# A change to a kernel

A Trainium2 kernel in Tile for eight cores. Each change is traced through the code before it is run; then its result is given, and at the end why.

## The inputs

From the reference program:

~~~python
D_MODEL = 1024
BATCH = 1
SEQ = 2048
DEPTH = 1
GRID_W = 64
CTX_LEN = 256
N_FOURIER_GROUPS = 4
FOURIER_GROUP_DIM = 128
FOURIER_WIDTH = N_FOURIER_GROUPS * FOURIER_GROUP_DIM
NA_HEADS = 8
HEAD_DIM = 64
NA_WIDTH = NA_HEADS * HEAD_DIM
IN_WIDTH = FOURIER_WIDTH + 3 * NA_WIDTH
WIN_ROWS = 8
WIN_COLS = 16
N_BRANCHES = 2
D_FF = 4 * D_MODEL
ROPE_THETA = 10000.0
NORM_EPS = 1e-6
N_MOD = 6
kernel_name = "hybrid_fourier_natten_dit_block"
_drawn_inputs = setup_float32
def setup_float32(seed: int = 0) -> dict:
    key = jax.random.key(0)
    ks = jax.random.split(key, 20)
    nrm = lambda k, shape, s: jax.random.normal(k, shape, jnp.float32) * s
    return {
        "x": nrm(ks[0], (BATCH, SEQ, D_MODEL), 1.0),
        "c": nrm(ks[1], (BATCH, D_MODEL), 1.0),
        "ctx": nrm(ks[2], (BATCH, CTX_LEN, D_MODEL), 1.0),
        "c_ctx": nrm(ks[3], (D_MODEL,), 1.0),
        "w_ada": nrm(ks[4], (DEPTH, D_MODEL, N_MOD * D_MODEL), D_MODEL ** -0.5),
        "b_ada": nrm(ks[5], (DEPTH, N_MOD * D_MODEL), 0.02),
        "norm1_g": 1.0 + nrm(ks[6], (DEPTH, D_MODEL), 0.02),
        "norm2_g": 1.0 + nrm(ks[7], (DEPTH, D_MODEL), 0.02),
        "w_in": nrm(ks[8], (DEPTH, D_MODEL, IN_WIDTH), D_MODEL ** -0.5),
        "q_norm_g": 1.0 + nrm(ks[9], (DEPTH, HEAD_DIM), 0.02),
        "k_norm_g": 1.0 + nrm(ks[10], (DEPTH, HEAD_DIM), 0.02),
        "rpb": nrm(ks[11], (DEPTH, NA_HEADS, 2 * WIN_ROWS - 1, 2 * WIN_COLS - 1), 0.1),
        "w_branch_gate": nrm(ks[12], (DEPTH, D_MODEL, N_BRANCHES * D_MODEL), D_MODEL ** -0.5),
        "w_fourier_out": nrm(ks[13], (DEPTH, FOURIER_WIDTH, D_MODEL), FOURIER_WIDTH ** -0.5),
        "w_attn_out": nrm(ks[14], (DEPTH, NA_WIDTH, D_MODEL), NA_WIDTH ** -0.5),
        "w_out": nrm(ks[15], (DEPTH, D_MODEL, D_MODEL), D_MODEL ** -0.5),
        "w_mlp1": nrm(ks[16], (DEPTH, D_MODEL, D_FF), D_MODEL ** -0.5),
        "w_mlp2": nrm(ks[17], (DEPTH, D_FF, D_MODEL), D_FF ** -0.5),
    }
def setup_float32(seed=0):
    import zlib
    import numpy as np
    out = dict(_drawn_inputs(seed))
    spreads = {}
    factors = {'norm1_g': 8.0, 'norm2_g': 3.38, 'q_norm_g': 8.0, 'k_norm_g': 8.0, 'rpb': 8.0}
    for name, (base, spread) in spreads.items():
        noise = np.random.default_rng([zlib.crc32(name.encode()), seed]).standard_normal(out[name].shape)
        drawn = base * np.exp(spread * noise) if base else spread * noise
        out[name] = __import__('jax').numpy.asarray(drawn.astype(out[name].dtype))
    for name, factor in factors.items():
        out[name] = (out[name] * factor).astype(out[name].dtype)
    return out
def setup_inputs():
    return {k: jnp.asarray(v).astype(jnp.bfloat16) for k, v in setup_float32(0).items()}
~~~

## The kernel

This version passes the check below. Parts that the changes do not touch are left out, as marked.

~~~python
import numpy as np
import concourse.bass as bass
from concourse import mybir
BF = mybir.dt.bfloat16
F16 = mybir.dt.float16
F32 = mybir.dt.float32
ALU = mybir.AluOpType
# ... lines 8 to 13 stand in the diff
        "ctx": (None, eight, None),
        "rpb": (None, eight, None, None),
    }
def _tables():
    p = np.arange(128)
    ident = np.eye(128, dtype=np.float16)
    block = (p[:, None] // 16 == p[None, :] // 16).astype(np.float16)
    d = np.arange(128)[:, None]
    rt = np.concatenate(
# ... lines 23 to 33 left out
    inner = np.where(row_ok[:, :, None] & col_ok[:, None, :], 0.0, -30000.0).reshape(128, 576)
# ... lines 35 to 44 left out
    rope = np.zeros((8, 128, 4, 256), np.float16)
# ... lines 46 to 50 left out
    sel = np.zeros((4, 4, 2), np.float16)
    for m in range(4):
        sel[m, m] = 1.0
    flip = np.zeros((128, 128), np.float16)
    flip[p, a * 64 + 63 - c] = 1.0
    return consts, masks, cs_t, rope, sel.reshape(4, 8), flip
def kernel(tc, ins, outs):
    nc = tc.nc
    consts_np, masks_np, cs_np, rope_np, sel_np, flip_np = _tables()
    t_consts = nc.inline_tensor(consts_np, name="t_consts")
    t_masks = nc.inline_tensor(masks_np, name="t_masks")
    t_cs = nc.inline_tensor(cs_np, name="t_cs")
    t_rope = nc.inline_tensor(rope_np, name="t_rope")
    t_sel = nc.inline_tensor(sel_np, name="t_sel")
    t_flip = nc.inline_tensor(flip_np, name="t_flip")
    w_in = ins["w_in"][0].rearrange("(k p) n -> p k n", p=128)
    w_gate = ins["w_branch_gate"][0].rearrange("(k p) n -> p k n", p=128)
    w_fo = ins["w_fourier_out"][0].rearrange("(k p) n -> p k n", p=128)
    w_ao = ins["w_attn_out"][0].rearrange("(k p) n -> p k n", p=128)
    w_out = ins["w_out"][0].rearrange("(k p) n -> p k n", p=128)
    w_1 = ins["w_mlp1"][0].rearrange("(k p) n -> p k n", p=128)
    w_2 = ins["w_mlp2"][0].rearrange("(k p) n -> p k n", p=128)
    w_ada = ins["w_ada"][0].rearrange("(p k) n -> p k n", k=8)
    b_ada = ins["b_ada"]
    out = outs[0][0].rearrange("(t r p) n -> p r t n", r=8, t=2)
    with (
# ... lines 77 to 83 stand in the diff
            cnt[0] += 1
            return pool.tile(shape, dt, name=f"{name}_{cnt[0]}", offset=int(off * KB))
        def mm(shape, dt=F32):
            return pp.tile(shape, dt, name="mm", tag="mm", bufs=3)
        def big(shape, dt=F32):
            return pp.tile(shape, dt, name="big", tag="big", bufs=2)
        def aux(shape, dt=F32):
            return pp.tile(shape, dt, name="aux", tag="aux", bufs=1)
# ... lines 92 to 96 left out
        chain = []
        def load(dst, src, behind=None):
            d = nc.sync.dma_start(out=dst, in_=src)
            if behind is not None:
                after(d, behind, "the exchange goes first")
            elif len(chain) >= 2:
                after(d, chain[-2], "short DMA queue")
            chain.append(d)
            return d
        xt = S("xt", [128, 2, 1024], BF, 160)
        hxT = S("hxT", [128, 8, 288], F16, 164)
        qT = S("qT", [64, 8, 256], F16, 168.5)
        kT = S("kT", [64, 8, 288], F16, 172.5)
        vT = S("vT", [64, 8, 288], F16, 177)
        th = S("th", [128, 16, 256], F16, 181.5)
        cst = S("cst", [128, 512], F16, 189.5)
        ident, block, rtab, ones = (cst[:, 128 * i : 128 * i + 128] for i in range(4))
        msk = S("msk", [128, 640], F16, 190.5)
        colmask, inner = msk[:, 0:64], msk[:, 64:640]
# ... lines 116 to 123 left out
        gn = S("gn", [128, 16], F32, sm + 0.5625)
        gqk = S("gqk", [128, 16], F32, sm + 0.625)
        modA = S("modA", [128, 16], F32, sm + 0.6875)
        st = S("st", [128, 16], F32, sm + 0.75)
        sel = S("sel", [4, 8], F16, sm + 0.8125)
        bT = S("bT", [2, 128], BF, sm + 0.875)
        bT2 = S("bT2", [4, 128], BF, 61.25)
        cT = S("cT", [128, 2, 8], BF, sm + 1.125)
        cE = S("cE", [128, 2, 8], F32, sm + 1.1875)
        epsb = S("epsb", [128, 2], F32, sm + 1.25)
        nmx = S("nmx", [128, 16], F32, sm + 1.3125)
# ... lines 135 to 166 stand in the diff
            replica_groups=GROUPS,
            shared_outs=[ad1all[:], ad2all[:], kT[:], vT[:], qT[:], pall[:], yrecv[:]],
            sems=7,
        ) as cc:
            s_ad1, s_ad2, s_k, s_q, s_v, s_p, s_y = cc.sems
            nc.scalar.activation(out=cE[:], in_=cT[:], func=AF.Exp, scale=-1.0)
            nc.vector.tensor_scalar(out=cE[:], in0=cE[:], scalar1=1.0, scalar2=None, op0=ALU.add)
            nc.vector.reciprocal(out=cE[:], in_=cE[:])
            nc.vector.tensor_tensor(
                out=sT[:].rearrange("p k c -> p c k"), in0=cE[:], in1=cT[:], op=ALU.mult
            )
            pa = aux([128, 4])
            for m in range(2):
# ... lines 180 to 184 left out
                nc.tensor.matmul(o, lhsT=bT[:], rhs=sel[0:2, 2 * m : 2 * m + 2], start=False, stop=True)
            nc.vector.tensor_copy(ad1[:], pa[:])
            n = cc.remote_dma_broadcast_einops(
                ad1all[:].rearrange("p r m c -> p r (m c)"), ad1[:], remote_sem=s_ad1, repeat="R p f -> S p R f"
# ... lines 189 to 204 stand in the diff
                )
                nc.scalar.activation(out=st[0:pn, a:b], in_=st[0:pn, a:b], func=AF.Exp, scale=-0.5)
            for t in range(2):
                nc.vector.tensor_scalar(
# ... lines 209 to 232 stand in the diff
                nc.vector.scalar_tensor_tensor(
# ... lines 234 to 295 stand in the diff
                for j in range(4):
                    nc.tensor.matmul(pss[:], lhsT=block, rhs=sqk[:, j], start=j == 0, stop=j == 3)
                lnv = S("lnv", [128, nt], F32, 138)
                rst = S("rst", [128, nt], F16, 139.25 if w else 140)
                nc.scalar.activation(out=lnv[:], in_=pss[:], func=AF.Ln, bias=epsb[:, 1:2])
                nc.scalar.activation(out=rst[:], in_=lnv[:], func=AF.Exp, scale=-0.5)
                T0, T1 = tabs[w]
                ro = S("ro", [128, 2, 2, nt], F16, 141 if w else 143.5)
                for hf, T in ((0, T0), (1, T1)):
                    m0 = S("m0", [128, 4, 256], F16, 146 + 2 * hf)
                    nc.vector.tensor_tensor(out=m0[:], in0=raw[:, :, 0:256], in1=T[:], op=ALU.mult)
                    mv = m0[:].rearrange("p (a b) t -> p a b t", b=2)
                    nc.vector.tensor_tensor(out=ro[:, :, hf, 0:256], in0=mv[:, :, 0], in1=mv[:, :, 1], op=ALU.add)
                if w:
                    for j in range(4):
                        nc.vector.tensor_scalar(
                            out=ro[:, j // 2, j % 2, 256:288], in0=raw[:, j, 256:288],
                            scalar1=gqk[:, 4 + j : 5 + j], scalar2=None, op0=ALU.mult,
                        )
                rv = ro[:].rearrange("p a b t -> p (a b) t")
                nc.vector.tensor_tensor(
                    out=rv, in0=rv, in1=rst[:].unsqueeze(1).to_broadcast([128, 4, nt]), op=ALU.mult
                )
                if w:
                    n = cc.remote_dma_broadcast_einops(kT[:], rv, remote_sem=s_k, rearrange=pat)
                    cc.wait_inc(s_k, n, acquire=[kT[:]])
                else:
                    n = cc.remote_dma_broadcast_einops(qT[:], rv, remote_sem=s_q, rearrange=pat)
                    cc.wait_inc(s_q, n, acquire=[qT[:]])
            fT = S("fT", [128, 4, 256], F16, 152.5)
            def four(g):
# ... lines 327 to 332 left out
                nc.scalar.copy(fT[:, g], ps[:])
            def gate(m):
                ps = mm([128, 256])
                for k in range(8):
                    nc.tensor.matmul(
                        ps[:], lhsT=wg[m // 4][:, k, 128 * (m % 4) : 128 * (m % 4) + 128], rhs=hxT[:, k, 0:256],
                        start=k == 0, stop=k == 7,
                    )
# ... lines 341 to 350 stand in the diff
            for t in range(2):
                ps = mm([128, 4, 128])
                for g in range(4):
                    nc.tensor.matmul(
                        ps[:, g], lhsT=fT[:, g].rearrange("p (m e) -> p e m", e=2)[:, t], rhs=rtab,
                        start=True, stop=True,
                    )
                nc.scalar.copy(pq[:, t, 0:260].rearrange("p (g l) -> p g l", g=4), ps[:, :, 0:65])
                nc.vector.tensor_copy(pq[:, t, 260:512].rearrange("p (g l) -> p g l", g=4), ps[:, :, 65:128])
# ... lines 360 to 384 stand in the diff
            load(wad2[:], w_ada[:, :, bass.ds(pid * 512 + 2048, 512)])
            load(bT2[:], b_ada[0:1, bass.ds(pid * 512 + 2048, 512)].rearrange("o (m n) -> (o m) n", m=4))
            ao = S("ao", [128, 4, 1024], BF, 136)
            load(ao[:], w_ao)
# ... lines 389 to 396 stand in the diff
                    ptb[:, h, 0:7].rearrange("p a b -> p (a b)"), lhsT=flip[:],
                    rhs=tbf[:, 7 * h : 7 * h + 7].rearrange("p a b -> p (a b)"), start=True, stop=True,
                )
            tb = S("tb", [128, 14, 64], F16, 20)
            nc.scalar.copy(tb[:].rearrange("p (h a) b -> p h a b", h=2), ptb[:, :, 0:7])
            bE = {}
            for e, (t, i0) in enumerate(((0, 6), (1, 4), (14, 2), (15, 0))):
                bE[t] = S("bE", [128, 768], F16, 1.75 + 1.5 * e)
                nc.vector.memset(bE[t][:, 512:768], 0.0)
                nc.vector.tensor_tensor(
                    out=bE[t][:, 0:512].rearrange("p (a b) -> p a b", a=8), in0=tb[:, i0 : i0 + 8],
# ... lines 408 to 417 stand in the diff
            for u in range(16):
                nc.tensor.transpose(
                    pv[:, u], vT[:, u % 8, 128 * (u // 8) : 128 * (u // 8) + 128], ident[0:64, 0:64]
                )
            vc = S("vc", [64, 8, 32], F16, 36)
            nc.vector.tensor_copy(vc[:], vT[:, :, 256:288])
            for u in range(2):
                nc.tensor.transpose(
                    pv2[:, u], vc[:, 4 * u : 4 * u + 4].rearrange("d r t -> d (r t)"), ident[0:64, 0:64]
# ... lines 427 to 495 stand in the diff
                    out=yout[:, t], in0=pys[:, t % 8], scalar1=rsum[:, 16 + t : 17 + t], scalar2=None, op0=ALU.mult
                )
            eo = [S("eo", [128, 512], F16, 29 + e) for e in range(2)]
            yfT = S("yfT", [128, 4, 256], F16, 32)
            def seq(e):
                ps = mm([128, 512])
                for h, (c0, c1) in enumerate(((0, 260), (260, 512))):
                    for r in range(8):
                        nc.tensor.matmul(
                            ps[:, c0:c1], lhsT=csb[:, r, e, h], rhs=pall[:, r, e, c0:c1], start=r == 0, stop=r == 7
# ... lines 506 to 521 left out
            def flip_y(t, yf):
                pt = mm([128, 4, 128], F16)
# ... lines 524 to 527 left out
            def merge_f(m):
                ps = mm([128, 256])
                for k in range(4):
                    nc.tensor.matmul(
                        ps[:], lhsT=fo[:, k, 128 * m : 128 * m + 128], rhs=yfT[:, k], start=k == 0, stop=k == 3
                    )
                nc.vector.scalar_tensor_tensor(
                    out=uf[:, m], in0=th[:, m], scalar=1.0, in1=ps[:], op0=ALU.add, op1=ALU.mult
                )
            def ada2():
                pa = mm([128, 8])
                for m in range(4):
# ... lines 540 to 544 left out
                    nc.tensor.matmul(o, lhsT=bT2[:], rhs=sel[:, 2 * m : 2 * m + 2], start=False, stop=True)
                nc.vector.tensor_copy(ad2[:], pa[:].rearrange("p (m c) -> p m c", c=2)[:, :, 0])
                n = cc.remote_dma_broadcast_einops(
                    ad2all[:].rearrange("p m (h f) -> p (m h) f", h=2), ad2[:], remote_sem=s_ad2,
# ... lines 549 to 555 stand in the diff
            fill[8].append(lambda: yfs.update({0: spread(0), 1: spread(1)}))
# ... lines 557 to 590 stand in the diff
                        out=dg[:, w, k], in0=ident, scalar1=ad2all[:, col, k : k + 1], scalar2=f, op0=ALU.mult,
                        op1=ALU.mult,
                    )
                for h in range(2):
                    ps = mm([128, 512])
                    nc.tensor.matmul(
                        ps[:], lhsT=ones, rhs=dg[:, w, 4 * h : 4 * h + 4].rearrange("p a b -> p (a b)"),
# ... lines 598 to 607 left out
            for t in range(2):
                pt = mm([128, 4, 128], F16)
# ... lines 610 to 615 left out
        for m in range(8):
# ... lines 617 to 622 left out
            nc.vector.scalar_tensor_tensor(
                out=ua[:], in0=th[:, 8 + m], scalar=1.0, in1=ps[:], op0=ALU.add, op1=ALU.mult
            )
            nc.vector.tensor_tensor(out=mg[:, m], in0=uf[:, m], in1=ua[:], op=ALU.add)
# ... lines 627 to 637 stand in the diff
            ps = mm([128, nt])
            for k in range(8):
                nc.tensor.matmul(
                    ps[:], lhsT=w1[m // 4][:, k, 128 * (m % 4) : 128 * (m % 4) + 128], rhs=h2T[:, k, t0:t1],
                    start=k == 0, stop=k == 7,
                )
            rl = S("rl", [128, 256], BF, 186.5 + 0.5 * (m % 2))
            nc.scalar.activation(out=rl[:, 0:nt], in_=ps[:], func=AF.Relu)
            nc.vector.tensor_tensor(out=aT[m // 8][:, m % 8, t0:t1], in0=rl[:, 0:nt], in1=rl[:, 0:nt], op=ALU.mult)
        def wout(t):
            for h in range(2):
# ... lines 649 to 657 left out
                sq = S("sq2", [128, 512], F16, 180.5 + h)
# ... lines 659 to 671 left out
        def flip_x(t, xh2):
            pt = aux([128, 8, 128], F16)
            for k in range(8):
                nc.tensor.transpose(pt[:, k], xh2[:, 128 * k : 128 * k + 128], ident)
            for k in range(8):
                if k % 2:
                    nc.scalar.activation(
                        out=h2T[:, k, 128 * t : 128 * t + 128], in_=pt[:, k], func=AF.Identity,
                        scale=mod2[:, k : k + 1], bias=ad2all[:, 1, k : k + 1],
                    )
                else:
                    nc.vector.tensor_scalar(
# ... lines 684 to 717 stand in the diff
~~~

## The check

Each version is built for the chip and then run in the instruction-level simulator with its race detector on. The run must end, and the outputs must be finite and agree with the reference within bounds. A version can fail by a data race, a semaphore race, a deadlock, NaN or inf, wrong values, a read of memory that it has not written, or a refusal by the build. The simulator fills memory that was never written with NaN and refuses most reads of bytes that still belong to an earlier tile. Tile gives a tile its slot at its first write; tiles of one tag take their slots in the order in which the code first writes them, while other ready work may be reordered; a deadlock over slots is found when the kernel is built.

## Change 1, to the kernel above

~~~diff
--- before.py
+++ after.py
@@ -8,6 +8,7 @@
 AF = mybir.ActivationFunctionType
 KB = 1024
 GROUPS = [list(range(8))]
+ENGINES = {getattr(mybir.EngineType, e) for e in ("PE", "SP", "Pool", "DVE", "Activation")}
 def input_shard_spec():
     eight = ("core_a", "core_b", "hbm")
     return {
@@ -77,7 +78,7 @@
         tc.sbuf_pool(name="sb", bufs=1) as pool,
         tc.psum_pool(name="ps", bufs=1) as pp,
         tc.tile_pool(name="dr", bufs=1, space=bass.MemoryType.DRAM) as dpool,
-        tc.manual_schedule(engines={mybir.EngineType.PE, mybir.EngineType.SP, mybir.EngineType.Pool}),
+        tc.manual_schedule(engines=ENGINES),
     ):
         cnt = [0]
         def S(name, shape, dt, off):
@@ -135,32 +136,29 @@
         rsum = S("rsum", [128, 32], F32, sm + 1.375)
         gn_r = S("gn_r", [16, 128], BF, sm + 1.5)
         gq_r = S("gq_r", [8, 16], BF, sm + 1.75)
+        nc.scalar.dma_start(out=cT[:, 0], in_=ins["c"][0].rearrange("(p k) -> p k", k=8))
+        nc.scalar.dma_start(out=cT[:, 1], in_=ins["c_ctx"].rearrange("(p k) -> p k", k=8))
+        nc.scalar.preload_act_table_set("natural_log_exp_and_others")
         pid = nc.sync.partition_id()
-        pida = nc.scalar.partition_id()
         wad1 = S("wad1", [128, 8, 256], BF, 64)
         nc.sync.dma_start(out=wad1[:], in_=w_ada[:, :, bass.ds(pid * 256, 256)])
-        nc.scalar.dma_start(out=cT[:, 0], in_=ins["c"][0].rearrange("(p k) -> p k", k=8))
-        nc.scalar.dma_start(out=cT[:, 1], in_=ins["c_ctx"].rearrange("(p k) -> p k", k=8))
         for a in range(2):
-            nc.scalar.dma_start(out=xt[:, a], in_=ins["x"][0][bass.ds(pida * 128 + 1024 * a, 128)])
+            nc.sync.dma_start(out=xt[:, a], in_=ins["x"][0][bass.ds(pid * 128 + 1024 * a, 128)])
         nc.sync.dma_start(
             out=bT[:], in_=b_ada[0:1, bass.ds(pid * 256, 256)].rearrange("o (m n) -> (o m) n", m=2)
         )
-        nc.sync.dma_start(out=sel[:], in_=t_sel[:, :])
         ct = S("ct", [32, 1024], BF, 128)
-        nc.sync.dma_start(out=ct[:], in_=ins["ctx"][0])
-        nc.sync.dma_start(out=cst[:], in_=t_consts[:, :])
-        nc.scalar.preload_act_table_set("natural_log_exp_and_others")
-        win = {}
-        for idx, g in enumerate((2, 1, 3, 0)):
-            win[g] = S("win", [128, 8, 512], BF, 8 * idx)
-        chain.append(nc.sync.dma_start(out=win[3][:], in_=w_in[:, :, 1536:2048]))
+        nc.scalar.dma_start(out=ct[:], in_=ins["ctx"][0])
+        nc.scalar.dma_start(out=sel[:], in_=t_sel[:, :])
+        nc.scalar.dma_start(out=cst[:], in_=t_consts[:, :])
         nc.sync.dma_start(out=gn_r[0:8], in_=ins["norm1_g"][0].rearrange("(r c) -> r c", r=8))
         nc.sync.dma_start(out=gn_r[8:16], in_=ins["norm2_g"][0].rearrange("(r c) -> r c", r=8))
         nc.sync.dma_start(out=gq_r[0:4], in_=ins["q_norm_g"][0].rearrange("(j i) -> j i", j=4))
         nc.sync.dma_start(out=gq_r[4:8], in_=ins["k_norm_g"][0].rearrange("(j i) -> j i", j=4))
-        rope = S("rope", [128, 4, 256], F16, 157)
-        nc.sync.dma_start(out=rope[:], in_=t_rope[bass.ds(pid, 1)][0])
+        win = {}
+        for idx, g in enumerate((2, 1, 3, 0)):
+            win[g] = S("win", [128, 8, 512], BF, 8 * idx)
+        chain.append(nc.sync.dma_start(out=win[3][:, 0:4], in_=w_in[:, 0:4, 1536:2048]))
         nc.vector.memset(epsb[:, 0:1], 1e-6)
         nc.vector.memset(epsb[:, 1:2], 64e-6)
         with tc.collective(
@@ -189,16 +187,49 @@
             )
             first = cc.last_trigger
             cc.wait_inc(s_ad1, n, acquire=[ad1all[:]])
-            for g in (2, 1, 0):
-                load(win[g][:], w_in[:, :, 512 * g : 512 * g + 512], behind=first if g == 2 else None)
+            load(win[3][:, 4:8], w_in[:, 4:8, 1536:2048], behind=first)
+            rope = S("rope", [128, 4, 256], F16, 157)
+            load(rope[:], t_rope[bass.ds(pid, 1)][0])
+            load(win[2][:], w_in[:, :, 1024:1536])
+            rp = S("rp", [15, 128], BF, 56)
+            rps = S("rps", [15, 31], BF, 56.25)
+            load(rps[:], ins["rpb"][0, 0])
+            load(win[1][:], w_in[:, :, 512:1024])
+            rpd = dpool.tile([15, 128], BF, name="rpd")
+            nc.gpsimd.memset(rp[:], 0.0)
+            nc.gpsimd.tensor_copy(rp[:, 48:79], rps[:])
+            load(rpd[:], rp[:])
+            load(win[0][:], w_in[:, :, 0:512])
+            flip = S("flip", [128, 128], F16, 56.5)
+            load(flip[:], t_flip[:, :])
+            load(msk[:], t_masks[:, :])
+            tbf = S("tbf", [128, 14, 64], BF, 57)
+            for a in range(2):
+                src = bass.AP(rpd[:].tensor, rpd[:].offset + (1 - a) * 128, [[1, 64], [128, 14], [1, 64]])
+                load(tbf[64 * a : 64 * a + 64], src)
             wg = [S("wg", [128, 8, 512], BF, off) for off in (64, 72, 80, 88)]
             load(wg[0][:], w_gate[:, :, 0:512])
+            grep = S("grep", [8, 8, 16], BF, 61)
+            nc.vector.tensor_copy(grep[:], gq_r[:].unsqueeze(1).to_broadcast([8, 8, 16]))
+            pg = aux([128, 24])
+            nc.tensor.matmul(pg[:, 0:16], lhsT=gn_r[:], rhs=ident[0:16, 0:16], start=True, stop=True)
+            nc.tensor.matmul(
+                pg[:, 16:24], lhsT=grep[:].rearrange("p a b -> p (a b)"), rhs=ident[0:8, 0:8], start=True, stop=True
+            )
             sq = S("sq", [128, 1024], F16, 130)
+            sqx = S("sqx", [128, 1024], F16, 136)
             xh = S("xh", [128, 2, 1024], F16, 132)
             ch = S("ch", [32, 1024], F16, 138)
-            for t in range(2):
-                nc.scalar.activation(out=sq[:], in_=xt[:, t], func=AF.Square, accum_out=st[:, t : t + 1])
+            nc.scalar.activation(out=sq[:], in_=xt[:, 0], func=AF.Square, accum_out=st[:, 0:1])
+            nc.vector.tensor_tensor_reduce(
+                out=sqx[:], in0=xt[:, 1], in1=xt[:, 1], scale=1.0, scalar=0.0, op0=ALU.mult, op1=ALU.add,
+                accum_out=st[:, 1:2],
+            )
             nc.scalar.activation(out=sq[0:32], in_=ct[:], func=AF.Square, accum_out=st[0:32, 2:3])
+            nc.vector.tensor_copy(gn[:], pg[:, 0:16])
+            nc.vector.tensor_copy(gqk[:, 0:4], pg[:, 16:20])
+            nc.vector.tensor_scalar(out=gqk[:, 4:8], in0=pg[:, 20:24], scalar1=8.0, scalar2=None, op0=ALU.mult)
+            nc.vector.tensor_scalar(out=gqk[:, 8:16], in0=gqk[:, 0:8], scalar1=-1.0, scalar2=None, op0=ALU.mult)
             for a, b, pn in ((0, 2, 128), (2, 3, 32)):
                 nc.scalar.activation(
                     out=st[0:pn, a:b], in_=st[0:pn, a:b], func=AF.Ln, scale=1.0 / 1024, bias=epsb[0:pn, 0:1]
@@ -209,24 +240,15 @@
                     out=xh[:, t], in0=xt[:, t], scalar1=st[:, t : t + 1], scalar2=None, op0=ALU.mult
                 )
             nc.vector.tensor_scalar(out=ch[:], in0=ct[:], scalar1=st[0:32, 2:3], scalar2=None, op0=ALU.mult)
-            px = big([128, 8, 256], F16)
+            px = [mm([128, 4, 256], F16) for _ in range(2)]
             pc = mm([128, 8, 32], F16)
             for t in range(2):
                 for k in range(8):
-                    nc.tensor.transpose(px[:, k, 128 * t : 128 * t + 128], xh[:, t, 128 * k : 128 * k + 128], ident)
+                    nc.tensor.transpose(
+                        px[k // 4][:, k % 4, 128 * t : 128 * t + 128], xh[:, t, 128 * k : 128 * k + 128], ident
+                    )
             for k in range(8):
                 nc.tensor.transpose(pc[:, k], ch[:, 128 * k : 128 * k + 128], ident[0:32, 0:32])
-            grep = S("grep", [8, 8, 16], BF, 61)
-            nc.vector.tensor_copy(grep[:], gq_r[:].unsqueeze(1).to_broadcast([8, 8, 16]))
-            pg = mm([128, 24])
-            nc.tensor.matmul(pg[:, 0:16], lhsT=gn_r[:], rhs=ident[0:16, 0:16], start=True, stop=True)
-            nc.tensor.matmul(
-                pg[:, 16:24], lhsT=grep[:].rearrange("p a b -> p (a b)"), rhs=ident[0:8, 0:8], start=True, stop=True
-            )
-            nc.vector.tensor_copy(gn[:], pg[:, 0:16])
-            nc.vector.tensor_copy(gqk[:, 0:4], pg[:, 16:20])
-            nc.vector.tensor_scalar(out=gqk[:, 4:8], in0=pg[:, 20:24], scalar1=8.0, scalar2=None, op0=ALU.mult)
-            nc.vector.tensor_scalar(out=gqk[:, 8:16], in0=gqk[:, 0:8], scalar1=-1.0, scalar2=None, op0=ALU.mult)
             shf = ad1all[:, 0:4].rearrange("p r m c -> p (r m) c")
             scl = ad1all[:, 4:8].rearrange("p r m c -> p (r m) c")
             for c in range(2):
@@ -234,62 +256,82 @@
                     out=modA[:, 8 * c : 8 * c + 8], in0=scl[:, :, c], scalar=1.0, in1=gn[:, 0:8],
                     op0=ALU.add, op1=ALU.mult,
                 )
-            for k in range(8):
-                if k % 2 == 0:
-                    nc.vector.tensor_scalar(
-                        out=hxT[:, k, 0:256], in0=px[:, k], scalar1=modA[:, k : k + 1], scalar2=shf[:, k, 0:1],
-                        op0=ALU.mult, op1=ALU.add,
-                    )
-                else:
-                    nc.scalar.activation(
-                        out=hxT[:, k, 0:256], in_=px[:, k], func=AF.Identity, scale=modA[:, k : k + 1],
-                        bias=shf[:, k, 0:1],
-                    )
+            for k in range(4):
                 nc.vector.tensor_scalar(
-                    out=hxT[:, k, 256:288], in0=pc[:, k], scalar1=modA[:, 8 + k : 9 + k], scalar2=shf[:, k, 1:2],
+                    out=hxT[:, k, 0:256], in0=px[0][:, k], scalar1=modA[:, k : k + 1], scalar2=shf[:, k, 0:1],
                     op0=ALU.mult, op1=ALU.add,
+                )
+                if k == 0:
+                    hc = S("hc", [128, 8, 32], F32, 130)
+                    nc.vector.tensor_tensor(
+                        out=hc[:], in0=pc[:], in1=modA[:, 8:16].unsqueeze(2).to_broadcast([128, 8, 32]), op=ALU.mult
+                    )
+                    nc.vector.tensor_tensor(
+                        out=hxT[:, :, 256:288], in0=hc[:], in1=shf[:, :, 1:2].to_broadcast([128, 8, 32]), op=ALU.add
+                    )
+                nc.scalar.activation(
+                    out=hxT[:, 4 + k, 0:256], in_=px[1][:, k], func=AF.Identity, scale=modA[:, 4 + k : 5 + k],
+                    bias=shf[:, 4 + k, 0:1],
                 )
             pat = "R (S i) j c -> S (i j) R c"
             vr = S("vr", [128, 4, 288], F16, 150)
-            for j in range(4):
-                ps = mm([128, 288])
-                for k in range(8):
-                    nc.tensor.matmul(
-                        ps[:], lhsT=win[3][:, k].rearrange("p (q j) -> p j q", j=4)[:, j], rhs=hxT[:, k],
-                        start=k == 0, stop=k == 7,
-                    )
-                nc.scalar.copy(vr[:, j], ps[:])
-            n = cc.remote_dma_broadcast_einops(vT[:], vr[:], remote_sem=s_v, rearrange=pat)
-            cc.wait_inc(s_v, n, acquire=[vT[:]])
+            pv4 = [big([128, 2, 512]) for _ in range(2)]
+            for k in range(8):
+                for j in range(4):
+                    nc.tensor.matmul(
+                        pv4[j // 2][:, j % 2, 0:288], lhsT=win[3][:, k].rearrange("p (q j) -> p j q", j=4)[:, j],
+                        rhs=hxT[:, k], start=k == 0, stop=k == 7,
+                    )
+            for h in range(2):
+                nc.scalar.copy(vr[:, 2 * h : 2 * h + 2], pv4[h][:, :, 0:288])
             wperm, tabs = {}, {}
-            for w, g, off in ((1, 2, 32), (0, 1, 40)):
+            def permute(g, off):
                 wperm[g] = S("wperm", [128, 8, 4, 8, 16], BF, off)
                 for k in range(8):
                     nc.vector.tensor_copy(
                         wperm[g][:, k].rearrange("p j h i -> p h j i"),
                         win[g][:, k].rearrange("p (h j i) -> p h j i", h=8, j=4),
                     )
+            def tables(w):
                 T0 = S("T0", [128, 4, 256], F16, 48 + 4 * w)
                 T1 = S("T1", [128, 4, 256], F16, 50 + 4 * w)
                 for a in range(2):
                     for T, jj, src, neg in ((T0, 0, 0, 0), (T0, 1, 1, 1), (T1, 0, 1, 0), (T1, 1, 0, 0)):
                         j = 2 * a + jj
-                        nc.vector.tensor_scalar(
+                        nc.gpsimd.tensor_scalar(
                             out=T[:, j], in0=rope[:, 2 * a + src],
                             scalar1=gqk[:, 8 * neg + 4 * w + j : 8 * neg + 4 * w + j + 1], scalar2=None, op0=ALU.mult,
                         )
                 tabs[w] = (T0, T1)
+            permute(2, 32)
+            tables(1)
+            n = cc.remote_dma_broadcast_einops(vT[:], vr[:], remote_sem=s_v, rearrange=pat)
+            cc.wait_inc(s_v, n, acquire=[vT[:]])
+            tables(0)
+            permute(1, 40)
             def project(w, g):
                 nt = 288 if w else 256
                 raw = S("raw", [128, 4, nt], F16, 128 if w else 130.5)
                 sqk = S("sqk", [128, 4, nt], BF, 133 if w else 135.5)
                 wp = wperm[g][:].rearrange("p k j h i -> p k j (h i)")
+                if w:
+                    pk = [mm([128, nt]) for _ in range(3)] + [aux([128, nt])]
+                    for k in range(8):
+                        for j in range(4):
+                            nc.tensor.matmul(
+                                pk[j][:], lhsT=wp[:, k, j], rhs=hxT[:, k, 0:nt], start=k == 0, stop=k == 7
+                            )
                 for j in range(4):
-                    ps = mm([128, nt])
-                    for k in range(8):
-                        nc.tensor.matmul(ps[:], lhsT=wp[:, k, j], rhs=hxT[:, k, 0:nt], start=k == 0, stop=k == 7)
+                    if w:
+                        ps = pk[j]
+                    else:
+                        ps = big([128, nt])
+                        for k in range(8):
+                            nc.tensor.matmul(ps[:], lhsT=wp[:, k, j], rhs=hxT[:, k, 0:nt], start=k == 0, stop=k == 7)
                     nc.scalar.copy(raw[:, j], ps[:])
                     nc.vector.tensor_tensor(out=sqk[:, j], in0=raw[:, j], in1=raw[:, j], op=ALU.mult)
+                    if not w and j == 1:
+                        rotate(1, *kp)
                 return raw, sqk, nt
             def rotate(w, raw, sqk, nt):
                 pss = aux([128, nt])
@@ -341,10 +383,9 @@
                 nc.scalar.activation(out=th[:, m], in_=ps[:], func=AF.Tanh, scale=0.5)
             kp = project(1, 2)
             qp = project(0, 1)
-            rotate(1, *kp)
             four(0)
+            rotate(0, *qp)
             four(1)
-            rotate(0, *qp)
             four(2)
             four(3)
             pq = S("pq", [128, 2, 512], F16, 155)
@@ -360,25 +401,11 @@
             n = cc.remote_dma_broadcast_einops(pall[:], pq[:], remote_sem=s_p, repeat="R p a f -> S p R a f")
             cc.wait_inc(s_p, n, acquire=[pall[:]])
             p_sent = cc.last_trigger
-            flip = S("flip", [128, 128], F16, 56.5)
-            load(flip[:], t_flip[:, :])
-            load(msk[:], t_masks[:, :])
-            rp = S("rp", [15, 128], BF, 56)
-            rps = S("rps", [15, 31], BF, 56.25)
-            load(rps[:], ins["rpb"][0, 0])
-            nc.vector.memset(rp[:], 0.0)
-            nc.vector.tensor_copy(rp[:, 48:79], rps[:])
-            rpd = dpool.tile([15, 128], BF, name="rpd")
-            load(rpd[:], rp[:])
-            tbf = S("tbf", [128, 14, 64], BF, 57)
-            for a in range(2):
-                src = bass.AP(rpd[:].tensor, rpd[:].offset + (1 - a) * 128, [[1, 64], [128, 14], [1, 64]])
-                load(tbf[64 * a : 64 * a + 64], src)
             load(wg[1][:], w_gate[:, :, 512:1024])
-            load(wg[2][:], w_gate[:, :, 1024:1536])
-            load(wg[3][:], w_gate[:, :, 1536:2048])
+            load(wg[2][:], w_gate[:, :, 1024:1536], behind=p_sent)
             csb = S("csb", [128, 8, 2, 2, 128], F16, 96)
             load(csb[:].rearrange("p a b c d -> p (a b c d)"), t_cs[bass.ds(pid, 1)][0])
+            load(wg[3][:], w_gate[:, :, 1536:2048])
             fo = S("fo", [128, 4, 1024], BF, 128)
             load(fo[:], w_fo)
             wad2 = S("wad2", [128, 8, 512], BF, 104)
@@ -389,8 +416,6 @@
             wo = S("wo", [128, 8, 1024], BF, 144)
             for h in range(2):
                 load(wo[:, :, 512 * h : 512 * h + 512], w_out[:, :, 512 * h : 512 * h + 512])
-            gate(0)
-            gate(1)
             ptb = big([128, 2, 8, 64])
             for h in range(2):
                 nc.tensor.matmul(
@@ -408,10 +433,51 @@
                     in1=colmask.unsqueeze(1).to_broadcast([128, 8, 64]), op=ALU.add,
                 )
             bI = S("bI", [128, 832], F16, 0)
-            nc.vector.memset(bI[:, 576:832], 0.0)
-            nc.vector.tensor_tensor(
-                out=bI[:, 0:576], in0=tb[:, 2:11].rearrange("p a b -> p (a b)"), in1=inner, op=ALU.add
-            )
+            nc.vector.memset(bI[:, 512:768], 0.0)
+            for c0, c1, i0 in ((0, 512, 0), (512, 576, 768)):
+                nc.vector.tensor_tensor(
+                    out=bI[:, i0 : i0 + c1 - c0],
+                    in0=tb[:, 2 + c0 // 64 : 2 + c1 // 64].rearrange("p a b -> p (a b)"), in1=inner[:, c0:c1],
+                    op=ALU.add,
+                )
+            gate(0)
+            gate(1)
+            yout = S("yout", [128, 16, 64], F16, 27)
+            live = {}
+            def geom(t):
+                edge = t in bE
+                return edge, 768 if edge else 832, min(max(t - 2, 0), 12)
+            def score(t):
+                edge, nk, b0 = geom(t)
+                bias = bE[t] if edge else bI
+                ps = big([128, 1024])
+                qs = qT[:, t % 8, 128 * (t // 8) : 128 * (t // 8) + 128]
+                cuts = [b0, 8, b0 + 4] if b0 < 8 < b0 + 4 else [b0, b0 + 4]
+                for u0, u1 in zip(cuts, cuts[1:]):
+                    h, r0 = u0 // 8, u0 % 8
+                    nc.tensor.matmul(
+                        ps[:, 128 * (u0 - b0) : 128 * (u1 - b0)], lhsT=qs,
+                        rhs=kT[:, r0 : r0 + u1 - u0, 128 * h : 128 * h + 128], start=True, stop=True,
+                    )
+                if not edge:
+                    h, r0 = (b0 + 4) // 8, (b0 + 4) % 8
+                    nc.tensor.matmul(
+                        ps[:, 768:832], lhsT=qs, rhs=kT[:, r0, 128 * h : 128 * h + 64], start=True, stop=True
+                    )
+                nc.tensor.matmul(ps[:, 512:768], lhsT=qs, rhs=kT[:, :, 256:288], start=True, stop=True)
+                sc = S("sc", [128, 832], F32, 8 + 3.5 * (t % 2))
+                nc.vector.tensor_tensor_reduce(
+                    out=sc[:, 0:nk], in0=ps[:, 0:nk], in1=bias[:, 0:nk], scale=-1.0, scalar=3.0e38, op0=ALU.add,
+                    op1=ALU.min, accum_out=nmx[:, t : t + 1],
+                )
+                pr = S("pr", [128, 832], F16, 16 + 1.75 * (t % 2))
+                nc.scalar.activation(
+                    out=pr[:, 0:nk], in_=sc[:, 0:nk], func=AF.Exp, scale=-1.0, bias=nmx[:, t : t + 1],
+                    accum_out=rsum[:, t : t + 1],
+                )
+                live[t] = pr
+            score(0)
+            score(1)
             vtok = S("vtok", [128, 18, 64], F16, 24)
             pv = mm([128, 16, 64], F16)
             pv2 = aux([128, 2, 64], F16)
@@ -427,69 +493,30 @@
                 )
             nc.vector.tensor_copy(vtok[:, 0:16], pv[:])
             nc.vector.tensor_copy(vtok[:, 16:18], pv2[:])
-            yout = S("yout", [128, 16, 64], F16, 27)
-            live = {}
-            def geom(t):
-                edge = t in bE
-                return edge, 512 if edge else 576, 128 * min(max(t - 2, 0), 12)
-            def score(t):
-                edge, nl, k0 = geom(t)
-                nk = nl + 256
-                bias = bE[t] if edge else bI
-                ps = big([128, 1024])
-                qs = qT[:, t % 8, 128 * (t // 8) : 128 * (t // 8) + 128]
-                b0 = k0 // 128
-                cuts = [b0, 8, b0 + 4] if b0 < 8 < b0 + 4 else [b0, b0 + 4]
-                for u0, u1 in zip(cuts, cuts[1:]):
-                    h, r0 = u0 // 8, u0 % 8
-                    nc.tensor.matmul(
-                        ps[:, 128 * (u0 - b0) : 128 * (u1 - b0)], lhsT=qs,
-                        rhs=kT[:, r0 : r0 + u1 - u0, 128 * h : 128 * h + 128], start=True, stop=True,
-                    )
-                if not edge:
-                    h, r0 = (b0 + 4) // 8, (b0 + 4) % 8
-                    nc.tensor.matmul(
-                        ps[:, 512:576], lhsT=qs, rhs=kT[:, r0, 128 * h : 128 * h + 64], start=True, stop=True
-                    )
-                nc.tensor.matmul(ps[:, nl:nk], lhsT=qs, rhs=kT[:, :, 256:288], start=True, stop=True)
-                sc = S("sc", [128, 832], F32, 8 + 3.5 * (t % 2))
-                nc.vector.tensor_tensor_reduce(
-                    out=sc[:, 0:nk], in0=ps[:, 0:nk], in1=bias[:, 0:nk], scale=-1.0, scalar=3.0e38, op0=ALU.add,
-                    op1=ALU.min, accum_out=nmx[:, t : t + 1],
-                )
-                pr = S("pr", [128, 832], F16, 16 + 1.75 * (t % 2))
-                nc.scalar.activation(
-                    out=pr[:, 0:nk], in_=sc[:, 0:nk], func=AF.Exp, scale=-1.0, bias=nmx[:, t : t + 1],
-                    accum_out=rsum[:, t : t + 1],
-                )
-                live[t] = pr
             def flip_p(t):
-                edge, nl, k0 = geom(t)
+                edge, nk, b0 = geom(t)
                 pr = live[t]
                 pt = mm([128, 7, 128], F16)
-                cols = [(128 * u, 128) for u in range(4)]
-                cols += [] if edge else [(512, 64)]
-                cols += [(nl, 128), (nl + 128, 128)]
-                for u, (c0, w) in enumerate(cols):
-                    nc.tensor.transpose(pt[0:w, u], pr[:, c0 : c0 + w], ident)
+                for u in range(6):
+                    nc.tensor.transpose(pt[:, u], pr[:, 128 * u : 128 * u + 128], ident)
+                if not edge:
+                    nc.tensor.transpose(pt[0:64, 6], pr[:, 768:832], ident)
                 pT = S("pT", [128, 7, 128], F16, 19.5 + 1.75 * (t % 2))
-                if edge:
-                    nc.vector.tensor_copy(pT[:, 0:6], pt[:, 0:6])
-                else:
-                    nc.vector.tensor_copy(pT[:, 0:4], pt[:, 0:4])
-                    nc.scalar.copy(pT[0:64, 4], pt[0:64, 4])
-                    nc.vector.tensor_copy(pT[:, 5:7], pt[:, 5:7])
-                live[t] = (pT, cols)
+                nc.vector.tensor_copy(pT[:, 0:6], pt[:, 0:6])
+                if not edge:
+                    nc.vector.tensor_copy(pT[0:64, 6], pt[0:64, 6])
+                live[t] = pT
             def values(t):
-                edge, nl, k0 = geom(t)
-                pT, cols = live.pop(t)
+                edge, nk, b0 = geom(t)
+                pT = live.pop(t)
+                units = [b0, b0 + 1, b0 + 2, b0 + 3, 16, 17] + ([] if edge else [b0 + 4])
                 if t % 8 == 0:
                     live["y"] = aux([128, 8, 64])
                 pys = live["y"]
-                for u, (c0, w) in enumerate(cols):
-                    vi = k0 // 128 + u if c0 < nl else 16 + (c0 - nl) // 128
-                    nc.tensor.matmul(
-                        pys[:, t % 8], lhsT=pT[0:w, u], rhs=vtok[0:w, vi], start=u == 0, stop=u == len(cols) - 1
+                for u, vi in enumerate(units):
+                    w = 64 if u == 6 else 128
+                    nc.tensor.matmul(
+                        pys[:, t % 8], lhsT=pT[0:w, u], rhs=vtok[0:w, vi], start=u == 0, stop=u == len(units) - 1
                     )
                 nc.vector.reciprocal(out=rsum[:, 16 + t : 17 + t], in_=rsum[:, t : t + 1])
                 nc.vector.tensor_scalar(
@@ -549,7 +576,7 @@
                     repeat="R p f -> S p R f",
                 )
                 cc.wait_inc(s_ad2, n, acquire=[ad2all[:]])
-            fill = {t: [lambda t=t: gate(t + 2)] for t in range(14)}
+            fill = {t: [lambda t=t: gate(t + 2)] for t in range(12)}
             fill[6].append(lambda: seq(0))
             fill[7].append(lambda: seq(1))
             yfs = {}
@@ -557,34 +584,31 @@
             fill[9].append(lambda: flip_y(0, yfs[0]))
             fill[10].append(lambda: flip_y(1, yfs[1]))
             fill[11].append(ada2)
-            fill[14] = [lambda: merge_f(0), lambda: merge_f(1)]
-            fill[15] = [lambda: merge_f(2), lambda: merge_f(3)]
-            score(0)
+            fill[12] = [lambda: merge_f(0)]
+            fill[13] = [lambda: merge_f(1)]
+            fill[14] = [lambda: merge_f(2)]
+            fill[15] = [lambda: merge_f(3), lambda: merge_f(4)]
             for t in range(16):
-                if t < 15:
-                    score(t + 1)
-                if t >= 1:
-                    values(t - 1)
+                flip_p(t)
+                if t < 14:
+                    score(t + 2)
                 for f in fill[t]:
                     f()
-                flip_p(t)
-            merge_f(4)
-            values(15)
+                values(t)
             n = cc.remote_dma_broadcast_einops(
                 yrecv[:], yout[:], remote_sem=s_y, rearrange="R p (a S) f -> S p a R f"
             )
             cc.wait_inc(s_y, n, acquire=[yrecv[:]])
             y_sent = cc.last_trigger
+            w1, w2 = [], {}
+            for g in range(8):
+                w1.append(S("w1", [128, 8, 512], BF, (64, 72, 96, 112, 120, 80, 104, 88)[g]))
+                load(w1[g][:], w_1[:, :, 512 * g : 512 * g + 512], behind=y_sent if g == 4 else None)
+            gate(14)
+            gate(15)
             nc.scalar.preload_act_table_set("natural_log_exp_and_others")
-            w1, w2 = [], {}
-            def load1(g):
-                off = (64, 72, 0, 8, 16, 24, 32, 40)[g]
-                w1.append(S("w1", [128, 8, 512], BF, off))
-                load(w1[g][:], w_1[:, :, 512 * g : 512 * g + 512], behind=y_sent if g == 0 else None)
-            for g in range(6):
-                load1(g)
             gb = S("gb", [128, 2, 1024], F32, 48)
-            dg = S("dg", [128, 2, 8, 128], F16, 104)
+            dg = S("dg", [128, 2, 8, 128], F16, 44)
             for w, (col, f) in enumerate(((0, 0.5), (3, 1.0))):
                 for k in range(8):
                     nc.vector.tensor_scalar(
@@ -627,11 +651,9 @@
         x2 = S("x2", [128, 2, 1024], F32, 172.5)
         h2T = S("h2T", [128, 8, 256], F16, 164)
         aT = [S("aT", [128, 8, 256], BF, 128 + 4 * q) for q in range(4)]
-        load1(6)
-        load1(7)
         for g in range(8):
             h, q = g // 4, g % 4
-            w2[g] = S("w2", [128, 8, 512], BF, (80, 88, 96, 104, 112, 120, 144, 152)[g])
+            w2[g] = S("w2", [128, 8, 512], BF, (0, 8, 16, 24, 32, 40, 144, 152)[g])
             load(w2[g][:], w_2[:, 8 * q : 8 * q + 8, 512 * h : 512 * h + 512])
         def hidden(m, t0, t1):
             nt = t1 - t0
@@ -684,34 +706,54 @@
                         out=h2T[:, k, 128 * t : 128 * t + 128], in0=pt[:, k], scalar1=mod2[:, k : k + 1],
                         scalar2=ad2all[:, 1, k : k + 1], op0=ALU.mult, op1=ALU.add,
                     )
+        def hidden_tok(t):
+            for g in range(2):
+                ps = big([128, 512])
+                for k in range(8):
+                    nc.tensor.matmul(
+                        ps[:], lhsT=h2T[:, k, 128 * t : 128 * t + 128], rhs=w1[g][:, k], start=k == 0, stop=k == 7
+                    )
+                rt = S("rt", [128, 512], BF, 56 + g)
+                nc.scalar.activation(out=rt[:], in_=ps[:], func=AF.Relu)
+                at = S("at", [128, 512], BF, (187.5 if t else 58) + g)
+                nc.vector.tensor_tensor(out=at[:], in0=rt[:], in1=rt[:], op=ALU.mult)
+                toks[t, g] = at
+        def flip_a(t):
+            for g in range(2):
+                pt = mm([128, 4, 128], BF)
+                for u in range(4):
+                    nc.tensor.transpose(pt[:, u], toks[t, g][:, 128 * u : 128 * u + 128], identb)
+                nc.vector.tensor_copy(aT[0][:, 4 * g : 4 * g + 4, 128 * t : 128 * t + 128], pt[:])
+        toks = {}
+        identb = S("identb", [128, 128], BF, 61.25)
+        nc.vector.tensor_copy(identb[:], ident)
         xa = wout(0)
         xb = wout(1)
         flip_x(0, xa)
-        for m in range(8):
-            hidden(m, 0, 128)
+        hidden_tok(0)
         flip_x(1, xb)
-        for m in range(8):
-            hidden(m, 128, 256)
-        for m in range(8, 32):
+        flip_a(0)
+        hidden_tok(1)
+        for m in range(8, 12):
             hidden(m, 0, 256)
-        orecv = [S("orecv", [128, 8, 512], BF, 8 * q) for q in range(4)]
-        with tc.collective(replica_groups=GROUPS, shared_outs=[o[:] for o in orecv], sems=4) as cc:
-            for h in range(2):
-                for t in range(2):
-                    ps = big([128, 512])
-                    for k in range(32):
-                        nc.tensor.matmul(
-                            ps[:], lhsT=aT[k // 8][:, k % 8, 128 * t : 128 * t + 128], rhs=w2[4 * h + k // 8][:, k % 8],
-                            start=k == 0, stop=k == 31,
-                        )
-                    cs_ = slice(512 * h, 512 * h + 512)
-                    of = S("of", [128, 512], F32, 56 + 2 * (t % 2))
-                    nc.vector.tensor_tensor(out=of[:], in0=ps[:], in1=gb[:, 1, cs_], op=ALU.mult)
-                    ob = S("ob", [128, 512], BF, 32 + (2 * h + t))
-                    nc.vector.tensor_tensor(out=ob[:], in0=of[:], in1=x2[:, t, cs_], op=ALU.add)
-                    q = 2 * h + t
-                    n = cc.remote_dma_broadcast_einops(
-                        orecv[q][:], ob[:], remote_sem=cc.sems[q], repeat="R p f -> S p R f"
-                    )
-                    cc.wait_inc(cc.sems[q], n, acquire=[orecv[q][:]])
-                    nc.sync.dma_start(out=out[:, :, t, cs_], in_=orecv[q][:])
+        flip_a(1)
+        for m in range(12, 32):
+            hidden(m, 0, 256)
+        pieces = [(0, 0, 512, 0), (0, 0, 512, 1), (1, 0, 512, 0), (1, 0, 256, 1), (1, 256, 512, 1)]
+        orecv = [S("orecv", [128, 8, c1 - c0], BF, 64 + 8 * q) for q, (_, c0, c1, _) in enumerate(pieces)]
+        with tc.collective(replica_groups=GROUPS, shared_outs=[o[:] for o in orecv], sems=5) as cc:
+            for q, (h, c0, c1, t) in enumerate(pieces):
+                ps = big([128, c1 - c0])
+                for k in range(32):
+                    nc.tensor.matmul(
+                        ps[:], lhsT=aT[k // 8][:, k % 8, 128 * t : 128 * t + 128],
+                        rhs=w2[4 * h + k // 8][:, k % 8, c0:c1], start=k == 0, stop=k == 31,
+                    )
+                cs_ = slice(512 * h + c0, 512 * h + c1)
+                of = S("of", [128, c1 - c0], F32, 56 + 2 * (q % 2))
+                nc.vector.tensor_tensor(out=of[:], in0=ps[:], in1=gb[:, 1, cs_], op=ALU.mult)
+                ob = S("ob", [128, c1 - c0], BF, 104 + q)
+                nc.vector.tensor_tensor(out=ob[:], in0=of[:], in1=x2[:, t, cs_], op=ALU.add)
+                n = cc.remote_dma_broadcast_einops(orecv[q][:], ob[:], remote_sem=cc.sems[q], repeat="R p f -> S p R f")
+                cc.wait_inc(cc.sems[q], n, acquire=[orecv[q][:]])
+                nc.sync.dma_start(out=out[:, :, t, cs_], in_=orecv[q][:])
~~~

### Trace

1. Hunks in order.
- ENGINES: all five engines are manually ordered.
- Head: cT, ct, sel and cst go to the ACT queue, x to SP; `pida` goes; win[3] is split in two.
- Prologue: rope, rp/rps/rpd, flip, msk and tbf loads come earlier; rp work and T0/T1 go to Pool; pg goes to tag aux; sqx is new at 136.
- hxT: px becomes two mm tiles; hc is new at 130.
- Projections: V uses two big tiles k-outer, K uses three mm plus one aux; `rotate(1, *kp)` sits inside `project(0, 1)`.
- Loads: wg and csb are reordered.
- Attention: ctx moves to columns 512:768, the tail to 768:832; two scores run ahead.
- w1 moves to 64..128, w2 to 0..48 plus 144/152, dg to 44; gates 14 and 15 follow the w1 loads.
- MLP: hidden_tok, flip_a and identb are new; five output pieces, five sems, orecv at 64 + 8q.

2. PSUM space. A mm tile takes one bank (three slots), big 4 KB (two slots, four banks), aux one bank. That is 3 + 4 + 1 = 8 banks. px `[128, 4, 256]` F16 is 2048 B, pc 512 B, and pv4 `[128, 2, 512]` F32 4096 B: all fit.

3. Do interleaved groups clear each other's bits? V runs j inside k, and `pv4[j // 2][:, j % 2, 0:288]` gives each j its own 2 KiB bank. K's pk[0..2] are mm banks and pk[3] aux. The Trainium skill's PSUM page says that start clears one bank's bits in the written quadrants, so the four open groups do not meet. In score, bank 1 gets the tail (768:832) and then ctx (512:768). Both are single-matmul groups on disjoint columns, so the later clear harms no pending sum.

4. Slot cycles with every engine in order. px, px, pc fill mm; pk[0..2] need px, px and pc evacuated, which DVE and ACT do before any K evacuation. pg in aux needs pa, read by `nc.vector.tensor_copy(ad1[:], pa[:])`, earlier on DVE. pk[3] needs pg, read by the gn/gqk copies, also earlier. In project(0), after j=1, rotate(1) takes aux for pss; pk[3] was copied by ACT at the end of project(1). `kp` is bound before `qp = project(0, 1)` runs and tabs[1] is set. Q's j=2 big slot needs only ACT's j=0 copy. No cycle.

5. Pool and SP against each other. Pool: ad1 send, rp memset, rp copy (needs the rps load), tables(1) (needs rope, gqk), V send, tables(0), K send. SP issues win[3] second half, rope, win[2], rps, win[1], then rpd, which needs Pool's copy. Up to wg[0] SP needs nothing from the V send. gqk on DVE needs only gn_r and gq_r, loaded before the collective. Pool touches only SBUF here, so the ban on PSUM is kept. tbf reads rpd to element 128 + 63 + 13·128 + 63 = 1918 of 1920.

6. Moved writers. win[3] halves 0:4 and 4:8 cover eight k. `st[:, 1:2]` now comes from tensor_tensor_reduce mult/add, scale 1, start 0, F32 accumulator: a sum of squares. sqx 136–138 misses xh (132–136) and ch (138–140). hc 130–131 reuses sq after its last write; raw for K (128–130.25) comes after hc is read. hc multiplies by modA[:, 8:16] and adds shf column 1, the former per-k pair.

7. Attention, by hand. t=0: edge, nk=768, b0=0; bias 0:512 plus zeros. t=7: b0=5, cuts [5, 8, 9], tail unit 9, nk=832. t=13: b0=11, tail unit 15. t=15: b0=12, edge. bI takes tb[2:10] at 0:512 and tb[10:11] at 768:832, with inner cut likewise and zeros at 512:768; all 832 are written, and 1664 B end at 1.625 KB before bE. Transposes 0–5 are full and 6 has 64 rows; values pair them with b0..b0+3, 16, 17, b0+4. ctx token order is (r, t) in both kT and vc. The sums agree.

8. Order: `flip_p(t)`, `score(t + 2)`, fills, `values(t)`. pr slot t%2 is rewritten by score(t+2) after flip_p(t) has read it; pT slot t%2 after values(t−2). score(2)'s big slot needs score(0)'s DVE read, already issued. Gates run 0, 1, 2..13, then 14, 15; fill has keys 0..15. merge_f(0..4) are all called, the same five as before in this stretch.

9. w1[7] at 88 is written in code before gate(14) and gate(15) read wg[3] (88–96). Is wg[3] lost or the build stuck? A release depends on all accessors, so the load waits on SP; PE's gates and ACT's tanh need nothing later from SP. The earlier version already loaded w2 at 144 and 152 over wo (144–160) ahead of the wout calls. w1[5] at 80 follows gate(11), w1[6] at 104 follows ada2, w1[2] at 96 follows seq.

10. w1[3] and w1[4] at 112–128, inside the collective. What lay there is not printed; pall's offset is in left-out lines, as are those of uf and whatever else may share dg's 44–48. Printed tiles there are only wperm (40–48), read by project. If pall lies at 112, its readers, seq, come at trips 6 and 7, before the loads. Nothing printed shows a conflict.

11. MLP. hidden_tok g=0,1 gives hidden columns 0..1023, from w1[0] and w1[1]; flip_a puts column 512g + 128u + p at aT[0][:, 4g + u], as hidden(m) did for m = 4g + u. The remaining m run 8..31. identb is BF like at and pt. rt 56–58, at 58–60 and 187.5–189.5 end before cst at 189.5; identb at 61.25 takes bT2's bytes after ada2. PE order hidden_tok(0), flip_x(1), flip_a(0) leaves DVE evacuations in the same order.

12. Output: pieces cover h=0 for both t, h=1 t=0, and h=1 t=1 as 0:256 and 256:512. orecv ends at 72, 80, 88, 92, 100; ob 104–109; of 56–60 after gb's end at 56. They lie over w1, and the former orecv at 0..32 lay over w1 bytes under the same collective entry.

13. The riskiest new access is the w1 load at 88, closed by the release after gate(15); the unprinted owners of 112–128 and 44–48 are the remaining doubt. No printed line yields a fault, so a pass is forecast.

Verdict before the run: it passes the check (chance of passing: 75 in 100).

### Result

The version passed the check.

## Why change 1 passed

A near version deadlocked:

~~~text
concourse.bass_interp.DeadlockException: Deadlock detected!
Tile identb_179_1505 (needed by I-1506, InstTensorCopy from kernel.py::729) is waiting for a slot of tag 'offset=167424 bytes=256 bufs=1 align_bytes=32' of pool 'sb' (bufs=1); live tiles on the bytes of that tag's free slots: xt_1_104.
Tile orecv_218_1967 (needed by I-1972, InstRemoteDMABroadcastHostgenTriggerAnt from kernel.py::744) is waiting for a slot of tag 'offset=65536 bytes=8192 bufs=1 align_bytes=32' of pool 'sb' (bufs=1); all of that tag's slots are held by w1_144_1318.
[cut]
~~~

From that version to this one:

~~~diff
--- before.py
+++ after.py
@@ -716,5 +716,5 @@
                 rt = S("rt", [128, 512], BF, 56 + g)
                 nc.scalar.activation(out=rt[:], in_=ps[:], func=AF.Relu)
-                at = S("at", [128, 512], BF, 58 + g + 2 * t)
+                at = S("at", [128, 512], BF, (187.5 if t else 58) + g)
                 nc.vector.tensor_tensor(out=at[:], in0=rt[:], in1=rt[:], op=ALU.mult)
                 toks[t, g] = at
@@ -726,5 +726,5 @@
                 nc.vector.tensor_copy(aT[0][:, 4 * g : 4 * g + 4, 128 * t : 128 * t + 128], pt[:])
         toks = {}
-        identb = S("identb", [128, 128], BF, 163.5)
+        identb = S("identb", [128, 128], BF, 61.25)
         nc.vector.tensor_copy(identb[:], ident)
         xa = wout(0)
~~~

The tightest spot is `identb`, first written by `nc.vector.tensor_copy(identb[:], ident)` just ahead of `xa = wout(0)`, with all five engines in manual order. At 61.25 KB it takes the 256 B of `bT2`, whose reader is the matmul in `ada2`, run from `fill[11]`. That old tile is finished long before the copy.

The near version put it at 163.5 KB (167424 B), inside `xt` at 160–164 KB. The message says `identb` waits for bytes where `xt_1_104` is live. The last reader of `xt` is likely the residual add in `wout`, whose lines are left out. It would come after the copy in order, so copy and reader wait on each other. The `orecv` line, held up by `w1_144`, is likely a consequence, since the stalled code also keeps `w1` in use. The rule is the check's: a tile gets its slot at its first write, so its old owner's accesses must not be held up behind that write.

The `at` line makes the room: with `58 + g + 2 * t`, t=1 and g=1 gave 61–62 KB, over 61.25. Now t=1 takes 187.5–189.5, after `rl` ends at 187.5 and before `cst`. It covers the tail of `th`, last read by `in0=th[:, 8 + m]`, earlier in order.

On a chip. No chip run of this version is shown, and a pass in the simulator leaves that open.

The trace in hindsight. Step 11 decided it, placing `identb` on `bT2`'s bytes after `ada2`; it did not name `th` under 187.5–189.5. Step 13's riskiest access, `w1` at 88, is not where the near version broke.

False steps:
- Step 1, "cT, ct, sel and cst go to the ACT queue": `cT` already used `nc.scalar.dma_start`.
- Step 1, "rope, rp/rps/rpd, flip, msk and tbf loads come earlier": the `rope` load comes later. It stood before the collective and now follows the second half of `win[3]` inside it.
- Step 5, "needs only gn_r and gq_r": `pg` also reads `grep` and `ident` from `cst`.
- Step 10, "Printed tiles there are only wperm": `w2[5]` at 40–48 also covers `dg`, harmlessly, since `dg`'s matmuls come first in code.
- Step 12, "ob 104–109": the last piece is 512 B, so it ends at 108.5.

Step 10 rested on left-out lines; the pass settles its doubt about 112–128 and 44–48 for the simulator.

To carry over. When a change puts every engine in written order and adds a tile at a fixed offset, check that every access to the tile whose bytes it takes comes before its first write, or can run without passing that write.
